# A change to a kernel

A Trainium2 kernel in raw Bass. Each change is traced through the code before it is run; then its result is given, and at the end why.

## The inputs

From the reference program:

~~~python
D_MODEL = 1024
BATCH = 1
SEQ = 128
DEPTH = 2
DEC_BATCH = 1
DEC_SEQ = 512
PAST_LEN = 256
GRID_W = 64
Q_BLOCK = 128
ROPE_THETA = 10000.0
EPS = 1e-6
N_MOD = 6
HEAD_DIM = 64
MIX_W = D_MODEL
MLA_HEADS = 6
MLA_NOPE = 32
MLA_ROPE = 32
MLA_V = 64
KV_RANK = 128
GQA_HEADS = 6
GQA_KV_HEADS = 2
GQA_GROUP = GQA_HEADS // GQA_KV_HEADS
DIFF_HEADS = 4
DIFF_QK = 32
DIFF_V = 64
MLA_W = MLA_HEADS * MLA_V
GQA_W = GQA_HEADS * HEAD_DIM
DIFF_W = DIFF_HEADS * DIFF_V
IN_SIZES = (MLA_HEADS * (MLA_NOPE + MLA_ROPE), KV_RANK, MLA_ROPE,
            GQA_HEADS * HEAD_DIM, GQA_KV_HEADS * HEAD_DIM, GQA_KV_HEADS * HEAD_DIM,
            DIFF_HEADS * 2 * DIFF_QK, DIFF_HEADS * 2 * DIFF_QK, DIFF_HEADS * DIFF_V)
IN_COLS = sum(IN_SIZES)
N_GROUPS = 4
EXPERTS_PER_GROUP = 4
N_EXPERTS = N_GROUPS * EXPERTS_PER_GROUP
TOP_K = 2
D_FF_EXPERT = 256
kernel_name = 'hybrid_diffusion_prefix_trunk_step'
~~~

The reference program's inputs, by name, type and shape:

~~~text
x_prompt: float32 [1, 128, 1024]
x_sample: float32 [1, 512, 1024]
c: float32 [1, 1024]
cache_mla_ckv: float32 [1, 2, 256, 128]
cache_mla_krope: float32 [1, 2, 256, 32]
cache_gqa_k: float32 [1, 2, 256, 2, 64]
cache_gqa_v: float32 [1, 2, 256, 2, 64]
cache_diff_k: float32 [1, 2, 256, 4, 2, 32]
cache_diff_v: float32 [1, 2, 256, 4, 64]
c_ctx: float32 [1024]
norm1_g: float32 [2, 1024]
norm2_g: float32 [2, 1024]
w_mod: float32 [2, 1024, 6144]
b_mod: float32 [2, 6144]
w_in: float32 [2, 1024, 1952]
mla_kv_norm_g: float32 [2, 128]
mla_w_uk: float32 [2, 128, 6, 32]
mla_w_uv: float32 [2, 128, 6, 64]
gqa_q_norm_g: float32 [2, 64]
gqa_k_norm_g: float32 [2, 64]
diff_lambda: float32 [2, 4, 32]
diff_norm_g: float32 [2, 64]
w_out: float32 [2, 1024, 1024]
moe_w_group: float32 [2, 1024, 4]
moe_b_group: float32 [2, 4]
moe_w_router: float32 [2, 1024, 16]
moe_b_router: float32 [2, 16]
moe_w_gate: float32 [2, 16, 1024, 256]
moe_w_up: float32 [2, 16, 1024, 256]
moe_w_down: float32 [2, 16, 256, 1024]
final_norm_g: float32 [1024]
~~~

## The kernel

This version passes the check below. Parts that the changes do not touch are left out, as marked.

~~~python
from contextlib import ExitStack, nullcontext
import numpy as np
import concourse.bass as bass
from concourse import mybir
F32 = mybir.dt.float32
I32 = mybir.dt.int32
ALU = mybir.AluOpType
ACT = mybir.ActivationFunctionType
AX = mybir.AxisListType
P = 128
D = 1024
KC = D // P
DEPTH = 2
T_CTX, T_LAT, PAST = 128, 512, 256
NT = (T_CTX + T_LAT) // P
EPS = 1e-6
GRID_W = 64
ROPE_THETA = 10000.0
RANK = 128
HM, HG, GKV, GJ, HD = 6, 6, 2, 3, 4
FF = 256
NE, NGRP, EPG = 16, 4, 4
BLK = [(0, 512), (512, 928), (928, 1440), (1440, 1952)]
N_PAIR = 2 * NT * P
N_ET = (N_PAIR + NE * (P - 1)) // P
N_SLOT = N_ET * P
MIN_ET = -(-N_PAIR // P)
N_SMALL_IN = 18
NU = 2 + NT
KCOL = [0, 128, 768, 256, 384, 512, 640]
SEEN = [0, 1, 3, 4, 5, 6]
KEYS = NU * P
N_UNIT = HM + HG + 2 * HD
def score_map(h):
    if h < HM:
        return h // 2, h % 2, h // 2, h * 64, 64 ** -0.5
    if h < HM + HG:
        j, g = divmod(h - HM, GKV)
        return 3 + j, g, 3, 384 + g * 64, 64 ** -0.5
    m = h - HM - HG
    return 6 + m // 4, m % 4, 4 + m // 4, 512 + (m // 2) * 64, 32 ** -0.5
def out_column(h):
    if h < HM:
        return h * 64
    if h < HM + HG:
        j, g = divmod(h - HM, GKV)
        return 384 + (g * GJ + j) * 64
    return 768 + ((h - HM - HG) // 2) * 64
MAPS_OF_BLOCK = [[h for h in range(N_UNIT) if score_map(h)[0] == b] for b in range(8)]
WO_COLS = [(0, 384), (384, 768), (768, 1024)]
RING = 4
N_MOD = 12
MOD_MID = 6
def ring_uses():
    uses = [("mod", 0, j) for j in range(N_MOD)]
    for l in range(DEPTH):
        uses += [("in", l, b) for b in range(len(BLK))]
        uses += [("out", l, b) for b in range(len(WO_COLS))]
        if l + 1 < DEPTH:
            uses += [("mod", l + 1, j) for j in range(MOD_MID)]
        uses += [("moe", l, i) for i in range(N_ET)]
        if l + 1 < DEPTH:
            uses += [("mod", l + 1, j) for j in range(MOD_MID, N_MOD)]
    return uses
USES = ring_uses()
USE_AT = {u: g for g, u in enumerate(USES)}
USE_CUM = [16 * sum(u[0] != "moe" for u in USES[g % RING:g + 1:RING]) for g in range(len(USES))]
def trunk(nc, a, o):
    def scratch(name, shape, dt=F32):
        return nc.dram_tensor(name, shape, dt).ap()
    mod_rows = scratch("mod_rows", (DEPTH, 2, 6 * D))
    h_rows = scratch("h_rows", (NT * P, D))
    slot_token = scratch("slot_token", (N_SLOT, 1), I32)
    y_rows = scratch("y_rows", (N_SLOT, D))
    ctx = ExitStack()
    with ctx:
        def sb(name, cols, dt=F32):
            return ctx.enter_context(nc.sbuf_tensor(name, [P, cols], dt))
        def sem(name):
            return ctx.enter_context(nc.semaphore(name))
# ... lines 81 to 90 left out
        tri = sb("tri", P)
        rope = sb("rope", NT * 96)
        kv_g = sb("kv_g", RANK)
        qn_g = sb("qn_g", 64)
# ... lines 95 to 102 left out
        wuv = sb("wuv", 384)
        cond = sb("cond", KC * 2)
        cond_e = sb("cond_e", KC * 2)
        silu_c = sb("silu_c", KC * 2)
        modrow = sb("modrow", 2 * 512)
        modcol = sb("modcol", 2 * 2 * KC)
        small = sb("small", 160)
        negh = sb("negh", 16)
        desc = sb("desc", 4)
        k128 = sb("k128", NT)
# ... lines 113 to 117 left out
        slots_i = sb("slots_i", 2 * NT, I32)
        idx = sb("idx", N_ET, I32)
        experts_i = sb("experts_i", N_ET + 1, I32)
        ps = ctx.enter_context(nc.psum_tensor("ps", [P, 8, 512], F32))
        x_t = [x[:, t * D:(t + 1) * D] for t in range(NT)]
        hT = hT_region[:].rearrange("p (c n) -> p c n", c=KC)
        slot = [ring[:, s * 4096:(s + 1) * 4096] for s in range(RING)]
        kT = arena[:, 0:6 * KEYS].rearrange("p (j n) -> p j n", j=6)
        V0 = 6 * KEYS
        V = arena[:, V0:V0 + NU * 768].rearrange("p (u n) -> p u n", u=NU)
# ... lines 128 to 171 left out
        def mod_row(j):
            q, k = divmod(j % 8, 2)
            return modrow[32 * q:32 * q + 2, k * 512:(k + 1) * 512]
        mod_c = modcol[:].rearrange("p (j k c) -> p j k c", j=2, k=2)
        silu_v = silu_c[:].rearrange("p (k c) -> p k c", k=2)
        w_landed = [sem(f"w_landed{s}") for s in range(RING)]
        wgu_landed = [[sem(f"wgu_landed{l}_{s}") for s in range(RING)] for l in range(DEPTH)]
        wd_landed = [[sem(f"wd_landed{l}_{s}") for s in range(2)] for l in range(DEPTH)]
        s_setup_dma = sem("s_setup_dma")
        s_small = sem("s_small")
        s_vcache = sem("s_vcache")
        s_cond = sem("s_cond")
        s_modbias = sem("s_modbias")
        s_rowout = [sem(f"s_rowout{s}") for s in range(3)]
        s_modcol = sem("s_modcol")
# ... lines 187 to 190 left out
        s_scatter = sem("s_scatter")
        s_idx = sem("s_idx")
        s_hg = [[sem(f"s_hg{l}_{s}") for s in range(2)] for l in range(DEPTH)]
        s_yout = [[sem(f"s_yout{l}_{s}") for s in range(2)] for l in range(DEPTH)]
# ... lines 195 to 243 left out
        h2_ready = sem("h2_ready")
        h2T_done = sem("h2T_done")
        h2T_evac_d = sem("h2T_evac_d")
        h2T_evac_a = sem("h2T_evac_a")
        rt_done = sem("rt_done")
        lg_ready = sem("lg_ready")
        r_sub = sem("r_sub")
        r_exp = sem("r_exp")
        r_mask = sem("r_mask")
        r_count = sem("r_count")
        slots_ready = sem("slots_ready")
        experts_ready = sem("experts_ready")
        gt_done = [sem(f"gt_done{l}") for l in range(DEPTH)]
        gt_evac_d = [sem(f"gt_evac_d{l}") for l in range(DEPTH)]
        gt_evac_a = [sem(f"gt_evac_a{l}") for l in range(DEPTH)]
        gu_done = [sem(f"gu_done{l}") for l in range(DEPTH)]
        sig_done = [sem(f"sig_done{l}") for l in range(DEPTH)]
        hid_ready = [sem(f"hid_ready{l}") for l in range(DEPTH)]
        ht_done = [sem(f"ht_done{l}") for l in range(DEPTH)]
        ht_evac = [sem(f"ht_evac{l}") for l in range(DEPTH)]
        dn_done = [sem(f"dn_done{l}") for l in range(DEPTH)]
        y_evac_d = [sem(f"y_evac_d{l}") for l in range(DEPTH)]
        y_evac_a = [sem(f"y_evac_a{l}") for l in range(DEPTH)]
        y1_ready = sem("y1_ready")
        f_ss = sem("f_ss")
        f_rs = sem("f_rs")
        f_out = sem("f_out")
        N_Q = NT * 8
        N_S = NT * N_UNIT
        N_S5 = (NT - 1) * N_UNIT
        block = ctx.enter_context(nc.Block())
        def row_b(v, n, parts=P):
            return v.unsqueeze(0).to_broadcast([parts, n])
        def key_norm_rows(pool, l, t, rsqrt):
            pool.wait_ge(ss9_ready, l * NT + t + 1)
            rsqrt(rs9, ss9, 9).then_inc(rs9_ready, 1)
            if t == 0:
                pool.wait_ge(k_ready, l * NT + 1)
                pool.wait_ge(z_used_a, l * 3 * NT + 3)
                kb = k_view[0]
                for dst, src in (
                        (o["new_mla_ckv"][0, l], kb[:, 0:128]),
                        (o["new_mla_krope"][0, l], kb[:, 160:192]),
                        (o["new_gqa_k"][0, l].rearrange("s g n -> s (g n)"), kb[:, 256:384]),
                        (o["new_diff_k"][0, l].rearrange("s h k n -> s (h k n)"), kb[:, 384:640]),
                        (o["new_gqa_v"][0, l].rearrange("s g n -> s (g n)"), V[:, 2, 384:512]),
                        (o["new_diff_v"][0, l].rearrange("s h n -> s (h n)"), V[:, 2, 512:768])):
                    pool.dma_start(dst, src).then_inc(s_ctxout, 16)
        def y_copy_a(act, l, i):
            with if_used(act, i):
                act.wait_ge(dn_done[l], i + 1)
                y_buffer_free(act, l, i)
                act.activation(y_out[i % 2][:, 512:1024], ps[:, 6, :], ACT.Copy).then_inc(y_evac_a[l], 1)
        def y_buffer_free(eng, l, i):
            if i >= 2:
                eng.wait_ge(s_yout[l][i % 2], 16 * (i // 2))
        tiles_used = {}
        def load_tiles_used(eng, l):
            eng.wait_ge(experts_ready, l + 1)
            tiles_used[eng] = eng.value_load(experts_i[0:1, N_ET:N_ET + 1], min_val=MIN_ET, max_val=N_ET)
        def if_used(eng, i):
            return eng.If(tiles_used[eng] > i) if i >= MIN_ET else nullcontext()
        RT = [0]
        def rt(n, base=work):
            v = base[:, RT[0]:RT[0] + n]
            RT[0] += n
            return v
        def v3(v, n):
            return v.rearrange("p (t n) -> p t n", n=n)
        def v4(v):
            return v.rearrange("p (t g e) -> p t g e", t=NT, g=NGRP)
        r_gm, r_gs, r_gex, r_gtop = rt(5), rt(20), rt(20), rt(5)
        r_t1, r_t2, r_t3, r_og = rt(20), rt(20), rt(5), rt(20)
        r_sel, r_es, r_m1, r_m2, r_o1, r_o2 = rt(80), rt(20), rt(5), rt(5), rt(20), rt(20)
        r_es2, r_d, r_ex2, r_den = rt(20), rt(5), rt(5), rt(5)
        r_O1, r_O2, r_M = rt(80), rt(80), rt(80)
        r_cn, r_rank, r_big, r_add = rt(80), rt(80), rt(400), rt(80)
        r_c, r_nt, r_incl, r_excl = rt(16), rt(16), rt(16), rt(16)
        r_sl, r_ex = rt(10), rt(N_ET)
        assert RT[0] <= 2048
        @block.sync
        def _(sp):
            def slot_free(g):
                uk, ul, ui = USES[g - RING]
                if uk == "mod":
                    sp.wait_ge(mod_done, ul * N_MOD + ui + 1)
                elif uk == "in":
                    sp.wait_ge(z_done, ul * 4 * NT + 4 * (NT - 1) + ui + 1)
                elif uk == "out":
                    sp.wait_ge(wo_done, ul * 15 + 3 * (NT - 1) + ui + 1)
                elif USES[g][0] == "moe":
                    sp.wait_ge(gu_done[ul], ui + 1)
                else:
                    for tile in range(ui % RING, ui + 1, RING):
                        if tile >= MIN_ET - RING:
                            with if_used(sp, tile):
                                sp.wait_ge(gu_done[ul], tile + 1)
            for g, (kind, l, i) in enumerate(USES):
                if kind == "moe" and i == 0:
                    load_tiles_used(sp, l)
                to = slot[g % RING]
                if kind == "moe":
                    with if_used(sp, i):
                        e = sp.snap(l * NE + sp.value_load(experts_i[0:1, i:i + 1], min_val=0, max_val=NE - 1))
                        slot_free(g)
                        dst = to.rearrange("p (c k n) -> p c k n", c=KC, k=2)
                        for k, name in enumerate(("moe_w_gate", "moe_w_up")):
                            sp.dma_start(dst[:, :, k, :],
                                         a[name].rearrange("l e (p c) f -> (l e) p c f", c=KC)[e]
                                         ).then_inc(wgu_landed[l][i % RING], 16)
                        if i >= 2:
                            sp.wait_ge(dn_done[l], i - 1)
                        else:
                            sp.wait_ge(wo_done, l * 15 + 15)
                        sp.dma_start(w_dn[i % 2].rearrange("p (c n) -> p c n", c=2),
                                     a["moe_w_down"].rearrange("l e (p c) n -> (l e) p c n", c=2)[e]
                                     ).then_inc(wd_landed[l][i % 2], 16)
                    continue
                if g >= RING:
                    slot_free(g)
                name, (c0, c1) = {"mod": ("w_mod", (i * 512, (i + 1) * 512)), "in": ("w_in", BLK[min(i, 3)]),
                                  "out": ("w_out", WO_COLS[min(i, 2)])}[kind]
                sp.dma_start(to[:, 0:KC * (c1 - c0)].rearrange("p (c n) -> p c n", c=KC),
                             a[name][l].rearrange("(p c) n -> p c n", c=KC)[:, :, c0:c1]
                             ).then_inc(w_landed[g % RING], 16)
        @block.gpsimd
        def _(pool):
            dma = pool.dma_start
            dma(x_t[0], a["x_prompt"][0]).then_inc(s_setup_dma, 16)
            dma(x[:, D:].rearrange("p (t n) -> p t n", t=NT - 1),
                a["x_sample"][0].rearrange("(t p) n -> p t n", p=P)).then_inc(s_setup_dma, 16)
            for l in range(DEPTH):
                for k in range(2):
                    dma(mod_rows[l, k], a["b_mod"][l]).then_inc(s_modbias, 16)
            dma(rope[:].rearrange("p (t n) -> p t n", t=NT),
                a["rope_table"].rearrange("(t p) n -> p t n", p=P)).then_inc(s_setup_dma, 16)
            for v in (ident[:], wuk[:], qz[:], k_tok[:], idx[:]):
                pool.memset(v, 0.0 if v is not None and v.dtype == F32 else 0)
            pool.memset(tri[:], 1.0)
            pool.memset(ones[:], 1.0)
            pool.memset(le[:], 1.0)
            pool.memset(lt[:], 1.0)
            pool.memset(negh[:], -0.5)
            pool.memset(inv9[:, 0:1], 1.0 / RANK)
            pool.memset(inv9[:, 1:9], 1.0 / 64)
            pool.iota(desc[:], pattern=[[-1, 4]], base=4, channel_multiplier=0,
                      allow_small_or_imprecise_dtypes=True)
            pool.iota(k128[:], pattern=[[P, NT]], base=0, channel_multiplier=0,
                      allow_small_or_imprecise_dtypes=True)
            pool.iota(iota_t[:], pattern=[[1, N_ET]], base=0, channel_multiplier=0,
                      allow_small_or_imprecise_dtypes=True)
            pool.iota(tok_id[:], pattern=[[P, NT]], base=0, channel_multiplier=1)
            pool.drain()
            pool.affine_select(out=ident[:], in_=ident[:], compare_op=ALU.not_equal, fill=1.0, base=0,
                               pattern=[[-1, P]], channel_multiplier=1)
            pool.affine_select(out=tri[:], in_=tri[:], compare_op=ALU.is_gt, fill=0.0, base=0,
                               pattern=[[1, P]], channel_multiplier=-1)
            pool.affine_select(out=lt[:], in_=lt[:], compare_op=ALU.is_gt, fill=0.0, base=0,
                               pattern=[[1, NT], [-1, NT]], channel_multiplier=0)
            pool.affine_select(out=le[:], in_=le[:], compare_op=ALU.is_ge, fill=0.0, base=0,
                               pattern=[[1, NE], [-1, NE]], channel_multiplier=0)
            dma(slot_token.rearrange("(p i) one -> p (i one)", p=P), idx[:]).then_inc(s_setup_dma, 16)
            pool.drain()
            pool.sem_inc(c_const, 1)
            def rsqrt(out, v, n):
                pool.tensor_scalar(v, v, EPS, None, ALU.add)
                pool.drain()
                return pool.tensor_tensor(out, v, negh[:, 0:n], ALU.pow)
            def mod_store(l, j):
                pool.wait_ge(mod_evac, l * N_MOD + j + 1)
                dma(mod_rows[l, :, j * 512:(j + 1) * 512], mod_row(j), accum_op=ALU.add
                    ).then_inc(s_rowout[j // 4], 16)
            def mod_columns(l):
                pool.wait_ge(s_rowout[0], 64 * (l + 1))
                if l >= 1:
                    pool.wait_ge(hT_evac, l * 2 * NT + 1)
                for k in range(2):
                    dma(mod_c[:, :, k, :],
                        mod_rows[l, k, 0:2 * D].rearrange("(j p c) -> p j c", j=2, c=KC)
                        ).then_inc(s_modcol, 16)
            def small_in(l):
                return [
                    (kv_g[:], row_b(a["mla_kv_norm_g"][l], RANK)),
                    (qn_g[:], row_b(a["gqa_q_norm_g"][l], 64)),
                    (kn_g[:], row_b(a["gqa_k_norm_g"][l], 64)),
                    (df_g[:], row_b(a["diff_norm_g"][l], 64)),
                    (lam_in[:], row_b(a["diff_lambda"].rearrange("l a b -> l (a b)")[l], 128)),
                    (lconst[:], row_b(a["layer_consts"][l], 8)),
                    (n1col[:], a["norm1_g"].rearrange("l (p c) -> l p c", c=KC)[l]),
                    (w_rt[:].rearrange("p (c n) -> p c n", c=KC)[:, :, 0:4],
                     a["moe_w_group"].rearrange("l (p c) n -> l p c n", c=KC)[l]),
                    (w_rt[:].rearrange("p (c n) -> p c n", c=KC)[:, :, 4:20],
# ... lines 436 to 451 left out
            def small_loads(l, k0, k1):
                for dst, src in small_in(l)[k0:k1]:
                    dma(dst, src).then_inc(s_small, 16)
            def value_loads(l):
                pool.wait_ge(x_ready, l * NT + NT)
                dma(V[:, 0:2, 384:512], a["cache_gqa_v"][0, l].rearrange("(b p) g n -> p b (g n)", p=P)
                    ).then_inc(s_vcache, 16)
                dma(V[:, 0:2, 512:768], a["cache_diff_v"][0, l].rearrange("(b p) h n -> p b (h n)", p=P)
                    ).then_inc(s_vcache, 16)
            def norm1_root(l, t):
                pool.wait_ge(ss1_ready, l * NT + t + 1)
                rsqrt(rs1[:, t:t + 1], ss1[:, t:t + 1], 1).then_inc(rs1_ready, 1)
            small_loads(0, 0, N_SMALL_IN)
            value_loads(0)
            pool.wait_ge(s_modbias, 64)
            for l in range(DEPTH):
                if l == 0:
                    for j in range(N_MOD):
                        mod_store(0, j)
                        if j == 3:
                            mod_columns(0)
                        if j >= N_MOD - 3 and j < N_MOD - 1:
                            norm1_root(0, j - (N_MOD - 3))
                for t in range(NT):
# ... lines 476 to 480 left out
                if l == 0:
                    dma(y_rows[MIN_ET * P:, :].rearrange("(i p) n -> p i n", p=P),
                        x_t[0].unsqueeze(1).to_broadcast([P, N_ET - MIN_ET, D])).then_inc(s_fill, 16)
                for t in range(NT):
                    pool.wait_ge(ss4_ready, l * NT + t + 1)
                    rsqrt(rs4, ss4, 4).then_inc(rs4_ready, 1)
                for k in range(3):
                    pool.wait_ge(s_rowout[k], 64 * (l + 1))
                dma(gate1c, row_b(mod_rows[l, 0, 2 * D:3 * D], D)).then_inc(s_gate1, 16)
                pool.wait_ge(pv_done, l * N_S + N_S)
                pool.wait_ge(s_ctxout, l * 96 + 96)
                dma(gate1l, row_b(mod_rows[l, 1, 2 * D:3 * D], D)).then_inc(s_gate1, 16)
                def rows(dst, j):
                    for k in range(2):
                        dma(dst[:, k, :], row_b(mod_rows[l, k, j * D:(j + 1) * D], D)
                            ).then_inc(s_bcast, 16)
                rows(a2b, 4)
                rows(b2b, 3)
                rows(gate2b, 5)
                dma(gain_b, row_b(a["norm2_g"][l], D)).then_inc(s_bcast, 16)
                for t in range(NT):
                    pool.wait_ge(ss2_ready, l * NT + t + 1)
                    rsqrt(rs2[:, t:t + 1], ss2[:, t:t + 1], 1).then_inc(rs2_ready, 1)
                    pool.wait_ge(h2_ready, l * NT + t + 1)
                    dma(h_rows[t * P:(t + 1) * P, :], h2).then_inc(s_hout, 16)
                if l + 1 < DEPTH:
                    mod_store(l + 1, 0)
                pool.wait_ge(slots_ready, l + 1)
                for k in range(2):
                    for t in range(NT):
                        c = k * NT + t
                        pool.indirect_dma_start(
                            out=slot_token, out_offset=bass.IndirectOffsetOnAxis(ap=slots_i[:, c:c + 1], axis=0),
                            in_=tok_id[:, t:t + 1], in_offset=None).then_inc(s_scatter, 16)
                pool.wait_ge(s_scatter, l * 160 + 160)
                dma(idx[:], slot_token.rearrange("(i p) one -> p (i one)", p=P), allow_slow_non_contiguous=True).then_inc(s_idx, 16)
                pool.wait_ge(s_idx, l * 16 + 16)
                pool.wait_ge(s_hout, l * 80 + 80)
                if l == 0:
                    pool.wait_ge(s_fill, 16)
                def y_store(i):
                    with if_used(pool, i):
                        pool.wait_ge(y_evac_d[l], i + 1)
                        pool.wait_ge(y_evac_a[l], i + 1)
                        dma(y_rows[i * P:(i + 1) * P, :], y_out[i % 2]).then_inc(s_yout[l][i % 2], 16)
                load_tiles_used(pool, l)
                for i in range(N_ET):
                    with if_used(pool, i):
# ... lines 529 to 532 left out
                        pool.indirect_dma_start(
                            out=hg[i % 2], out_offset=None, in_=h_rows,
                            in_offset=bass.IndirectOffsetOnAxis(ap=idx[:, i:i + 1], axis=0)
                        ).then_inc(s_hg[l][i % 2], 16)
                    if i >= 2:
                        y_store(i - 2)
                    if i == 1 and l + 1 < DEPTH:
                        for j in range(1, MOD_MID):
                            mod_store(l + 1, j)
                        mod_columns(l + 1)
                    if 3 <= i < 9 and l + 1 < DEPTH:
                        small_loads(l + 1, 3 * (i - 3), 3 * (i - 2))
                y_store(N_ET - 2)
# ... lines 546 to 549 left out
                for t in range(NT):
                    for k in range(2):
                        pool.indirect_dma_start(
                            out=y_in[t][k], out_offset=None, in_=y_rows,
                            in_offset=bass.IndirectOffsetOnAxis(ap=slots_i[:, k * NT + t:k * NT + t + 1], axis=0)
                        ).then_inc(s_yin[t], 16)
                if l + 1 < DEPTH:
                    norm1_root(l + 1, 0)
                    for j in range(MOD_MID, N_MOD - 2):
                        mod_store(l + 1, j)
                    norm1_root(l + 1, 1)
                    value_loads(l + 1)
                    for j in range(N_MOD - 2, N_MOD):
                        mod_store(l + 1, j)
            def y_leaves(t):
                pool.wait_ge(f_out, t + 1)
                dst = o["y_prompt"][0] if t == 0 else o["y_sample"][0, (t - 1) * P:t * P, :]
                dma(dst, x_t[t]).then_inc(s_final, 16)
            dma(gain_b, row_b(a["final_norm_g"], D)).then_inc(s_final, 16)
            for t in range(NT):
                pool.wait_ge(f_ss, t + 1)
                rsqrt(rsf[:, t:t + 1], ssf[:, t:t + 1], 1).then_inc(f_rs, 1)
                if t >= 1:
                    y_leaves(t - 1)
            y_leaves(NT - 1)
            pool.wait_ge(s_final, 16 * (NT + 1))
            pool.wait_ge(s_ctxout, DEPTH * 96)
        @block.scalar
        def _(act):
            for k, src in enumerate((a["c_ctx"], a["c"][0])):
                act.dma_start(cond[:, k * KC:(k + 1) * KC], src.rearrange("(p c) -> p c", c=KC)).then_inc(s_cond, 16)
            act.wait_ge(s_cond, 32)
            act.activation(cond_e[:], cond[:], ACT.Exp, scale=-1.0).then_inc(c_e, 1)
            def mod_copy(l, j):
                act.wait_ge(mod_done, l * N_MOD + j + 1)
                if j >= 8:
                    act.wait_ge(s_rowout[0], 64 * (l + 1))
                elif l >= 1:
                    act.wait_ge(s_rowout[j // 4], 64 * l)
                    act.wait_ge(s_rowout[2], 64 * l)
                act.activation(mod_row(j), ps[0:2, 2 + j % 2, :], ACT.Copy).then_inc(mod_evac, 1)
            def norm1_sums(l, t):
                act.wait_ge(x_ready, l * NT + t + 1)
                if t >= 2:
                    act.wait_ge(hT_done, l * 2 * NT + 2 * (t - 1))
                act.activation(xn[t % 2], x_t[t], ACT.Square, scale=D ** -0.5,
                               accum_out=ss1[:, t:t + 1]).then_inc(ss1_ready, 1)
            for j in range(N_MOD):
                mod_copy(0, j)
                if j in (3, 4):
                    norm1_sums(0, j - 3)
            def final_sums(t):
                act.wait_ge(x_ready, DEPTH * NT + t + 1)
                act.activation(work[:, 1024 * (t % 2):1024 * (t % 2 + 1)], x_t[t], ACT.Square, scale=D ** -0.5,
                               accum_out=ssf[:, t:t + 1]).then_inc(f_ss, 1)
                act.drain()
            for l in range(DEPTH):
                def hT_copy(t):
                    act.wait_ge(hT_done, l * 2 * NT + 2 * t + 2)
                    act.wait_ge(a1_ready, l + 1)
                    for q in range(4):
                        c = 4 + q
                        k = min(t, 1)
                        last = act.activation(hT[:, c, t * P:(t + 1) * P], ps[:, 7, q * P:(q + 1) * P],
                                              ACT.Identity, bias=mod_c[:, 0, k, c:c + 1],
                                              scale=mod_c[:, 1, k, c:c + 1])
                    last.then_inc(hT_evac, 1)
                def z_copies(t):
                    act.wait_ge(z_used_d, l * 4 * NT + 4 * t + 1)
                    act.activation(q_tok[t][:, 0:384].rearrange("p (h n) -> p h n", h=HM)[:, :, 0:32],
                                   ps[:, 0, 0:384].rearrange("p (h n) -> p h n", h=HM)[:, :, 0:32],
                                   ACT.Copy).then_inc(z_used_a, 1)
                    act.wait_ge(z_used_d, l * 4 * NT + 4 * t + 3)
                    act.activation(V[:, 2 + t, 384:512], ps[:, 2, 128:256], ACT.Copy).then_inc(z_used_a, 1)
                    act.wait_ge(z_used_d, l * 4 * NT + 4 * t + 4)
                    act.activation(V[:, 2 + t, 512:768], ps[:, 3, 256:512], ACT.Copy).then_inc(z_used_a, 1)
                def key_copies_a(u):
                    act.wait_ge(k1_done, l * NU + u + 1)
                    act.wait_ge(k2_done, l * NU + u + 1)
                    act.activation(ckvT[:], ps[:, 4, 0:128], ACT.Copy)
                    act.activation(kT[:, 3:6, KCOL[u]:KCOL[u] + P],
                                   ps[:, 4, 128:512].rearrange("p (j n) -> p j n", j=3),
                                   ACT.Copy).then_inc(kA_evac, 1)
                def key_copies_b(u):
                    act.wait_ge(k2_done, l * NU + u + 2)
                    act.activation(kT[:, 0:3, KCOL[u]:KCOL[u] + P],
                                   ps[:, 5, 0:384].rearrange("p (j n) -> p j n", j=3), ACT.Copy)
                    act.activation(V[:, u, 0:384], ps[:, 6, 0:384], ACT.Copy).then_inc(kB_evac, 1)
# ... lines 638 to 656 left out
                def query_copies(gb):
                    b = gb % 8
                    act.wait_ge(qt_done, l * N_Q + gb + 1)
                    src = ps[:, 7, (gb % 2) * P:(gb % 2 + 1) * P]
                    if b < 6:
                        act.activation(pair_q[b % 2][1][64:128, :], src[64:128, :], ACT.Copy).then_inc(qz_a, 1)
                    else:
                        act.activation(quad_q[b % 2][2][64:96, :], src[64:96, :], ACT.Copy)
                        act.activation(quad_q[b % 2][3][96:128, :], src[96:128, :], ACT.Copy).then_inc(qz_a, 1)
                def probs(n):
                    t, h = divmod(n, N_UNIT)
# ... lines 668 to 681 left out
                def probsT(n):
                    if n < N_UNIT:
                        return
                    act.wait_ge(pt5_done, l * N_S5 + n - N_UNIT + 1)
                    act.wait_ge(pv_done, l * N_S + n - 1)
                    act.activation(prT[n % 2][:, 384:768], ps[:, 5, 0:384], ACT.Copy).then_inc(pt5_evac, 1)
# ... lines 688 to 701 left out
                def oT_copy(t):
                    act.wait_ge(oT_done, l * 2 * NT + 2 * t + 2)
                    act.activation(hT[:, 4:8, t * P:(t + 1) * P],
                                   ps[:, 5, :].rearrange("p (c n) -> p c n", c=4), ACT.Copy).then_inc(oT_evac_a, 1)
                def norm2_sums(t):
                    act.wait_ge(xo_done, l * 15 + 3 * t + 3)
                    if t >= 1:
                        act.wait_ge(h2T_done, l * 2 * NT + 2 * t)
                        act.wait_ge(s_hout, l * 80 + 16 * t)
                    act.activation(h2, x_t[t], ACT.Square, scale=D ** -0.5,
                                   accum_out=ss2[:, t:t + 1]).then_inc(ss2_ready, 1)
                def h2T_copy(t):
                    act.wait_ge(h2T_done, l * 2 * NT + 2 * t + 2)
                    if t >= 1:
                        act.wait_ge(rt_done, l * NT + t)
                    act.activation(h2T[:, 4:8, :], ps[:, 7, :].rearrange("p (c n) -> p c n", c=4),
                                   ACT.Copy).then_inc(h2T_evac_a, 1)
# ... lines 719 to 747 left out
                def scale_first(t):
                    act.wait_ge(s_yin[t], l * 32 + 32)
                    act.activation(y_in[t][0], y_in[t][0], ACT.Copy, scale=rout_w[:, t:t + 1]).then_inc(y1_ready, 1)
# ... lines 751 to 770 left out
        def _(dve):
            tt, ts, stt, cp = dve.tensor_tensor, dve.tensor_scalar, dve.scalar_tensor_tensor, dve.tensor_copy
            red = dve.tensor_reduce
            dve.wait_ge(c_e, 1)
            ts(cond_e[:], cond_e[:], 1.0, None, ALU.add)
            dve.drain()
            dve.reciprocal(cond_e[:], cond_e[:])
            dve.drain()
            tt(silu_c[:], cond[:], cond_e[:], ALU.mult).then_inc(c_cond, 1)
            dve.wait_ge(c_const, 1)
            dve.wait_ge(s_setup_dma, 64)
            dve.sem_inc(x_ready, NT)
            dve.sem_inc(o_evac, 1)
            def final_scale(t):
                dve.wait_ge(s_final, 16)
                dve.wait_ge(f_rs, t + 1)
                stt(x_t[t], x_t[t], rsf[:, t:t + 1], gain_b, ALU.mult, ALU.mult).then_inc(f_out, 1)
            for l in range(DEPTH):
                dve.wait_ge(s_modcol, l * 32 + 32)
# ... lines 790 to 793 left out
                def norm_x(t):
                    dve.wait_ge(rs1_ready, l * NT + t + 1)
                    ts(xn[t % 2], x_t[t], rs1[:, t:t + 1], None, ALU.mult).then_inc(xn_ready, 1)
                def hT_copy(t):
                    dve.wait_ge(hT_done, l * 2 * NT + 2 * t + 1)
                    for c in range(4):
                        k = min(t, 1)
                        last = ts(hT[:, c, t * P:(t + 1) * P], ps[:, 7, c * P:(c + 1) * P],
                                  mod_c[:, 1, k, c:c + 1], mod_c[:, 0, k, c:c + 1], ALU.mult, ALU.add)
                    last.then_inc(hT_evac, 1)
                def rotate(t, src, H, w, outs):
# ... lines 805 to 807 left out
                    C = rope_c[:, 0:n].rearrange("p (h k w) -> p h k w", h=H, k=2)
                    S = rope_s[:, 0:n].rearrange("p (h k w) -> p h k w", h=H, k=2)
# ... lines 810 to 904 left out
                def query_copies(gb):
                    b = gb % 8
                    dve.wait_ge(qt_done, l * N_Q + gb + 1)
                    src = ps[:, 7, (gb % 2) * P:(gb % 2 + 1) * P]
                    if b < 6:
                        cp(pair_q[b % 2][0][0:64, :], src[0:64, :]).then_inc(qz_d, 1)
                    else:
                        cp(quad_q[b % 2][0][0:32, :], src[0:32, :])
                        cp(quad_q[b % 2][1][32:64, :], src[32:64, :]).then_inc(qz_d, 1)
                def row_max(n):
                    t, h = divmod(n, N_UNIT)
# ... lines 916 to 926 left out
                def probsT(n):
                    dve.wait_ge(pt4_done, l * N_S + n + 1)
                    if n >= 2:
                        dve.wait_ge(pv_done, l * N_S + n - 1)
                    w = P if n < N_UNIT else 384
                    cp(prT[n % 2][:, 0:w], ps[:, 4, 0:w]).then_inc(pt4_evac, 1)
                def head_out(n):
# ... lines 934 to 941 left out
                    O = ps[:, 6, (n % 2) * 64:(n % 2 + 1) * 64]
# ... lines 943 to 948 left out
                    else:
                        ts(dst, O, r, None, ALU.mult).then_inc(o_evac, 1)
                        if m >= 0:
                            dve.drain()
                def diff_sums(t):
                    od = q_tok[t][:, 768:1024]
                    sq = k_tok[:, 256:512]
                    tt(sq, od, od, ALU.mult)
                    dve.drain()
                    red(ss4, sq.rearrange("p (h n) -> p h n", h=HD), AX.X, ALU.add)
                    dve.drain()
                    ts(ss4, ss4, 1.0 / 64, None, ALU.mult).then_inc(ss4_ready, 1)
                def diff_norm(t):
                    od = q_tok[t][:, 768:1024].rearrange("p (h n) -> p h n", h=HD)
                    dve.wait_ge(rs4_ready, l * NT + t + 1)
                    tt(od, od, rs4.unsqueeze(2).to_broadcast([P, HD, 64]), ALU.mult)
                    dve.drain()
                    tt(od, od, df_g[:].unsqueeze(1).to_broadcast([P, HD, 64]), ALU.mult).then_inc(o_ready, 1)
# ... lines 967 to 986 left out
                def oT_copy(t):
                    dve.wait_ge(oT_done, l * 2 * NT + 2 * t + 1)
                    cp(hT[:, 0:4, t * P:(t + 1) * P],
                       ps[:, 4, :].rearrange("p (c n) -> p c n", c=4)).then_inc(oT_evac_d, 1)
                def x_add(t, b):
                    c0, c1 = WO_COLS[b]
                    n = 3 * t + b
                    if n == 0:
                        dve.wait_ge(s_gate1, (l + 1) * 32)
                        dve.wait_ge(s_fill, 16)
                    dve.wait_ge(wo_done, l * 15 + n + 1)
                    tt(xo_tmp[:, 0:c1 - c0], ps[:, n % 4, 0:c1 - c0], (gate1l if t else gate1c)[:, c0:c1], ALU.mult)
                    dve.drain()
                    tt(x_t[t][:, c0:c1], x_t[t][:, c0:c1], xo_tmp[:, 0:c1 - c0], ALU.add).then_inc(xo_done, 1)
                    dve.drain()
                def mixer_in(t):
                    k = min(t, 1)
                    if t == 0:
                        dve.wait_ge(s_bcast, (l + 1) * (16 * 7))
                        for q in range(2):
                            stt(a2b[:, q, :], a2b[:, q, :], 1.0, gain_b, ALU.add, ALU.mult)
                        dve.drain()
                    dve.wait_ge(rs2_ready, l * NT + t + 1)
                    stt(h2, x_t[t], rs2[:, t:t + 1], a2b[:, k, :], ALU.mult, ALU.mult)
                    dve.drain()
                    tt(h2, h2, b2b[:, k, :], ALU.add).then_inc(h2_ready, 1)
                def h2T_copy(t):
                    dve.wait_ge(h2T_done, l * 2 * NT + 2 * t + 1)
                    if t >= 1:
                        dve.wait_ge(rt_done, l * NT + t)
                    cp(h2T[:, 0:4, :], ps[:, 6, :].rearrange("p (c n) -> p c n", c=4)).then_inc(h2T_evac_d, 1)
                def logits_in(t):
                    dve.wait_ge(rt_done, l * NT + t + 1)
                    tt(logits[:, t, :], ps[:, 6, 0:20], b_rt[:], ALU.add).then_inc(lg_ready, 1)
# ... lines 1021 to 1036 left out
                G, E = logits[:, :, 0:4], logits[:, :, 4:20]
                def bc(v, n):
                    return v.unsqueeze(2).to_broadcast([P, NT, n])
                def first_of(vals, top, out):
                    tt(v3(r_t1, 4), vals, bc(top, 4), ALU.is_equal)
                    dve.drain()
                    tt(v3(r_t2, 4), v3(r_t1, 4), desc[:].unsqueeze(1).to_broadcast([P, NT, 4]), ALU.mult)
                    dve.drain()
                    red(r_t3, v3(r_t2, 4), AX.X, ALU.max)
                    dve.drain()
                    tt(v3(out, 4), v3(r_t2, 4), bc(r_t3, 4), ALU.is_equal)
                    dve.drain()
# ... lines 1049 to 1114 left out
                dve.drain()
                ts(experts_i[0:1, 0:N_ET], r_ex[0:1, :], float(NE - 1), None, ALU.min).then_inc(experts_ready, 1)
                tt(r_O1, r_O1, r_rank, ALU.mult)
                tt(r_O2, r_O2, r_rank, ALU.mult)
# ... lines 1119 to 1123 left out
                def rows_in(i):
                    with if_used(dve, i):
                        dve.wait_ge(gt_done[l], i + 1)
                        if i >= 2:
                            dve.wait_ge(gu_done[l], i - 1)
                        cp(hgT[i % 2][:, 0:4, :], ps[:, 0, :].rearrange("p (c n) -> p c n", c=4)).then_inc(gt_evac_d[l], 1)
                def hidden(i):
                    with if_used(dve, i):
                        G_ = ps[:, 2 + i % 2, :]
# ... lines 1133 to 1142 left out
                def hiddenT(i):
                    with if_used(dve, i):
                        dve.wait_ge(ht_done[l], i + 1)
                        if i >= 2:
                            dve.wait_ge(dn_done[l], i - 1)
                        cp(hidT[i % 2], ps[:, 4, 0:FF].rearrange("p (c n) -> p c n", c=2)).then_inc(ht_evac[l], 1)
                def y_copy(i):
                    with if_used(dve, i):
                        dve.wait_ge(dn_done[l], i + 1)
                        y_buffer_free(dve, l, i)
                        cp(y_out[i % 2][:, 0:512], ps[:, 5, :]).then_inc(y_evac_d[l], 1)
# ... lines 1154 to 1164 left out
                for t in range(NT):
# ... lines 1166 to 1171 left out
                    dve.drain()
                    tt(x_t[t], x_t[t], y1, ALU.add).then_inc(x_ready, 1)
                    dve.drain()
                    if l == DEPTH - 1 and t >= 2:
# ... lines 1176 to 1179 left out
        def _(pe):
            mm = pe.matmul
            def tr(out, in_):
                return pe.transpose(out, in_, ident[:])
# ... lines 1184 to 1188 left out
            def mod_chunk(l, j):
                g = USE_AT["mod", l, j]
                pe.wait_ge(w_landed[g % RING], USE_CUM[g])
                if l * N_MOD + j >= 1:
                    pe.wait_ge(mod_evac, max(l * N_MOD + j - 1, 1))
                w = slot[g % RING].rearrange("p (c n) -> p c n", c=KC)
                for c in range(KC):
                    last = mm(ps[0:2, 2 + j % 2, :], silu_v[:, :, c], w[:, c, :],
                              start=(c == 0), stop=(c == KC - 1))
                last.then_inc(mod_done, 1)
# ... lines 1199 to 1201 left out
            for l in range(DEPTH):
                w_slots = {}
                def landed(kind, i):
                    g = USE_AT[kind, l, i]
                    pe.wait_ge(w_landed[g % RING], USE_CUM[g])
                    return slot[g % RING]
                def hT_round(t, r):
                    pe.wait_ge(xn_ready, l * NT + t + 1)
                    pe.wait_ge(hT_evac, l * 2 * NT + 2 * t + r + 1)
                    for q in range(4):
                        last = tr(ps[:, 7, q * P:(q + 1) * P], xn[t % 2][:, 4 * r + q:D:KC])
                    last.then_inc(hT_done, 1)
# ... lines 1214 to 1230 left out
                def keys1(u):
                    kt = k_view[u % 2]
                    if u < 2:
                        pe.wait_ge(s_small, (l + 1) * (16 * N_SMALL_IN))
                    else:
                        pe.wait_ge(k_ready, l * NT + u - 1)
                    pe.wait_ge(kA_evac, l * NU + u + 1)
                    tr(ps[:, 4, 0:128], kt[:, 0:128])
                    tr(ps[:, 4, 128:256], kt[:, 256:384])
                    tr(ps[:, 4, 256:384], kt[:, 384:512])
                    tr(ps[:, 4, 384:512], kt[:, 512:640]).then_inc(k1_done, 1)
                def keys2(u):
                    kt = k_view[u % 2]
                    pe.wait_ge(kA_evac, l * NU + u + 2)
                    pe.wait_ge(kB_evac, l * NU + u + 1)
                    for j in range(3):
                        mm(ps[:, 5, j * P:(j + 1) * P], wuk[:, j * P:(j + 1) * P], ckvT[:], start=True, stop=False)
                        mm(ps[:, 5, j * P:(j + 1) * P], kt[:, 128:256], ident[:], start=False, stop=True)
                    mm(ps[:, 6, 0:384], ckvT[:], wuv[:], start=True, stop=True).then_inc(k2_done, 1)
# ... lines 1250 to 1269 left out
                def query_block(gb):
                    t, b = divmod(gb, 8)
                    if gb == 0:
                        pe.wait_ge(k_ready, l * NT + NT)
                        pe.wait_ge(z_used_a, (l + 1) * (3 * NT))
                        pe.wait_ge(hT_evac, (l + 1) * (2 * NT) + 1)
                    if gb >= 1:
                        pe.wait_ge(qz_d, l * N_Q + gb)
                        pe.wait_ge(qz_a, l * N_Q + gb)
                    tr(ps[:, 7, (gb % 2) * P:(gb % 2 + 1) * P],
                       q_tok[t][:, b * P:(b + 1) * P]).then_inc(qt_done, 1)
# ... lines 1281 to 1343 left out
                def oT_round(t, r):
                    pe.wait_ge(o_ready, l * NT + t + 1)
                    if t >= 1:
                        pe.wait_ge((oT_evac_d, oT_evac_a)[r], l * NT + t)
                    else:
                        pe.wait_ge(pt4_evac, l * N_S + N_S)
                        pe.wait_ge(pt5_evac, l * N_S5 + N_S5)
                    for q in range(4):
                        last = tr(ps[:, 4 + r, q * P:(q + 1) * P], q_tok[t][:, 4 * r + q:D:KC])
                    last.then_inc(oT_done, 1)
# ... lines 1354 to 1382 left out
                def router(t):
                    pe.wait_ge(h2T_evac_d, l * NT + t + 1)
                    pe.wait_ge(h2T_evac_a, l * NT + t + 1)
                    w = w_rt[:].rearrange("p (c n) -> p c n", c=KC)
                    for c in range(KC):
                        last = mm(ps[:, 6, 0:20], h2T[:, c, :], w[:, c, :], start=(c == 0), stop=(c == KC - 1))
                    last.then_inc(rt_done, 1)
# ... lines 1390 to 1412 left out
                def rows_T(i):
                    with if_used(pe, i):
                        pe.wait_ge(s_hg[l][i % 2], 16 * (i // 2 + 1))
                        if i >= 1:
                            pe.wait_ge(gt_evac_d[l], i)
                            pe.wait_ge(gt_evac_a[l], i)
                        else:
                            pe.wait_ge(xo_done, l * 15 + 15)
                        for c in range(KC):
                            last = tr(ps[:, c // 4, (c % 4) * P:(c % 4 + 1) * P], hg[i % 2][:, c:D:KC])
                        last.then_inc(gt_done[l], 1)
# ... lines 1424 to 1437 left out
                def hidden_T(i):
                    with if_used(pe, i):
                        pe.wait_ge(hid_ready[l], i + 1)
                        if i >= 1:
                            pe.wait_ge(ht_evac[l], i)
                        for c in range(2):
                            last = tr(ps[:, 4, c * P:(c + 1) * P], hid[i % 2][:, c:FF:2])
                        last.then_inc(ht_done[l], 1)
# ... lines 1446 to 1475 left out
_INS = ['x_prompt', 'x_sample', 'c', 'cache_mla_ckv', 'cache_mla_krope', 'cache_gqa_k', 'cache_gqa_v',
# ... lines 1477 to 1480 left out
_OUTS = [('y_prompt', (1, T_CTX, D)), ('y_sample', (1, T_LAT, D)),
# ... lines 1482 to 1497 left out
def _layer_consts():
    out = np.zeros((DEPTH, 8), np.float32)
    for i in range(DEPTH):
        lam_init = 0.8 - 0.6 * float(np.exp(-0.3 * i))
        out[i, 0], out[i, 1] = lam_init, 1.0 - lam_init
    return out
def kernel(**inputs):
# ... lines 1505 to 1511 left out
    for name, v in given.items():
        arrays[f"in_{name}"] = v
        a[name] = nc.dram_tensor(f"in_{name}", v.shape, mybir.dt.from_np(v.dtype), kind="ExternalInput").ap()
    for name, shape in _OUTS:
        o[name] = nc.dram_tensor(f"out_{name}", shape, F32, kind="ExternalOutput").ap()
# ... lines 1517 to 1520 left out
~~~

## The check

Each version is built for the chip and then run in the instruction-level simulator with its race detector on. The run must end, and the outputs must be finite and agree with the reference within bounds. A version can fail by a data race, a semaphore race, a deadlock, NaN or inf, wrong values, a read of memory that it has not written, or a refusal by the build. The simulator fills memory that was never written with NaN and refuses most reads of bytes that still belong to an earlier tile. The race detector takes semaphore waits and drains, with what follows from them, as order. Queue order serves between TensorE's matmuls and transposes, except in the row-tile case below; on another engine it does not order a compute instruction's write after an earlier compute instruction's read, whatever the distance. It also counts as data races, when nothing orders them, two engines on one PSUM bank and 32-partition quadrant, reads included; two matmuls from different row tiles of one tiling mode into one bank and quadrant; and two Pool instructions in which different Q7 cores both read or both write the same 16 partitions, the cores being counted from each operand's start partition. A wait on an engine's compute instruction covers its earlier compute instructions. Most reads of SBUF or PSUM bytes last written under another tensor's name are refused, padding included.

## Change 1, to the kernel above

~~~diff
--- before.py
+++ after.py
@@ -323,6 +323,8 @@
         assert RT[0] <= 2048
         @block.sync
         def _(sp):
+            for k, src in enumerate((a["c_ctx"], a["c"][0])):
+                sp.dma_start(cond[:, k * KC:(k + 1) * KC], src.rearrange("(p c) -> p c", c=KC)).then_inc(s_cond, 16)
             def slot_free(g):
                 uk, ul, ui = USES[g - RING]
                 if uk == "mod":
@@ -341,6 +343,8 @@
             for g, (kind, l, i) in enumerate(USES):
                 if kind == "moe" and i == 0:
                     load_tiles_used(sp, l)
+                if kind == "moe" and i == 1:
+                    sp.wait_ge(s_idx, l * 16 + 16)
                 to = slot[g % RING]
                 if kind == "moe":
                     with if_used(sp, i):
@@ -369,14 +373,6 @@
         @block.gpsimd
         def _(pool):
             dma = pool.dma_start
-            dma(x_t[0], a["x_prompt"][0]).then_inc(s_setup_dma, 16)
-            dma(x[:, D:].rearrange("p (t n) -> p t n", t=NT - 1),
-                a["x_sample"][0].rearrange("(t p) n -> p t n", p=P)).then_inc(s_setup_dma, 16)
-            for l in range(DEPTH):
-                for k in range(2):
-                    dma(mod_rows[l, k], a["b_mod"][l]).then_inc(s_modbias, 16)
-            dma(rope[:].rearrange("p (t n) -> p t n", t=NT),
-                a["rope_table"].rearrange("(t p) n -> p t n", p=P)).then_inc(s_setup_dma, 16)
             for v in (ident[:], wuk[:], qz[:], k_tok[:], idx[:]):
                 pool.memset(v, 0.0 if v is not None and v.dtype == F32 else 0)
             pool.memset(tri[:], 1.0)
@@ -402,13 +398,19 @@
                                pattern=[[1, NT], [-1, NT]], channel_multiplier=0)
             pool.affine_select(out=le[:], in_=le[:], compare_op=ALU.is_ge, fill=0.0, base=0,
                                pattern=[[1, NE], [-1, NE]], channel_multiplier=0)
-            dma(slot_token.rearrange("(p i) one -> p (i one)", p=P), idx[:]).then_inc(s_setup_dma, 16)
             pool.drain()
             pool.sem_inc(c_const, 1)
+            dma(x_t[0], a["x_prompt"][0]).then_inc(s_setup_dma, 16)
+            dma(x[:, D:].rearrange("p (t n) -> p t n", t=NT - 1),
+                a["x_sample"][0].rearrange("(t p) n -> p t n", p=P)).then_inc(s_setup_dma, 16)
+            for l in range(DEPTH):
+                for k in range(2):
+                    dma(mod_rows[l, k], a["b_mod"][l]).then_inc(s_modbias, 16)
+            dma(rope[:].rearrange("p (t n) -> p t n", t=NT),
+                a["rope_table"].rearrange("(t p) n -> p t n", p=P)).then_inc(s_setup_dma, 16)
+            dma(slot_token.rearrange("(p i) one -> p (i one)", p=P), idx[:]).then_inc(s_setup_dma, 16)
             def rsqrt(out, v, n):
-                pool.tensor_scalar(v, v, EPS, None, ALU.add)
-                pool.drain()
-                return pool.tensor_tensor(out, v, negh[:, 0:n], ALU.pow)
+                return pool.tensor_scalar(out, v, EPS, -0.5, ALU.add, ALU.pow)
             def mod_store(l, j):
                 pool.wait_ge(mod_evac, l * N_MOD + j + 1)
                 dma(mod_rows[l, :, j * 512:(j + 1) * 512], mod_row(j), accum_op=ALU.add
@@ -576,8 +578,6 @@
             pool.wait_ge(s_ctxout, DEPTH * 96)
         @block.scalar
         def _(act):
-            for k, src in enumerate((a["c_ctx"], a["c"][0])):
-                act.dma_start(cond[:, k * KC:(k + 1) * KC], src.rearrange("(p c) -> p c", c=KC)).then_inc(s_cond, 16)
             act.wait_ge(s_cond, 32)
             act.activation(cond_e[:], cond[:], ACT.Exp, scale=-1.0).then_inc(c_e, 1)
             def mod_copy(l, j):
~~~

### Trace

1. Hunks in order.
 - Sync queue: the two `cond` loads, each `.then_inc(s_cond, 16)`, now open this queue.
 - Weight loop: `sp.wait_ge(s_idx, l * 16 + 16)` is added at `kind == "moe" and i == 1`.
 - Pool start: the loads of `x_t[0]`, the rest of `x`, four `mod_rows` rows and `rope` leave the top.
 - Pool, after `pool.sem_inc(c_const, 1)`: those loads and the `slot_token` store reappear there.
 - `rsqrt`: add, drain and `tensor_tensor` pow become one `tensor_scalar(out, v, EPS, -0.5, ALU.add, ALU.pow)`.
 - Scalar queue: the two `cond` loads leave.

2. Does anyone read `cond` too early? Two DMAs of 16 give 32, and `act.wait_ge(s_cond, 32)` stands before the Exp. VectorE waits `c_e` 1, which the Exp raises, then reads `cond`. The Trainium skill says the full count means all data landed. SP may issue a plain HWDGE copy, as ScalarE may. Columns 0-7 and 8-15 are disjoint. Closed.

3. Can the `s_idx` wait close a cycle? Numbering at l=0: mod 0-11, in 12-15, out 16-18, mod(1,0..5) 19-24, moe 0 at 25 (slot 1). With N_PAIR=1280, N_ET=3312//128=25 and MIN_ET=10. When SP stands at moe 1 (use 26), uses up to 25 are issued. `s_idx` needs Pool to pass `mod_store(1, 0)`, that is `mod_evac` >= 13, whose weights are use 19, already issued. It then needs `slots_ready` 1, the 10 scatters (160) and the index load.

4. Could something on that path need moe 1's weights? Pool's first `hg` gather is issued after its own `s_idx` wait, and `rows_T(0)` waits `s_hg[0][0]` >= 16, so no tile row can reach TensorE before the index load. Issuing moe 0 needs `slot_free(25)`: mod(1,2), `mod_done` >= 15, and `wo_done` 15. SP passes both before the new wait. Chunk 2 needs use 21 and `mod_evac` >= 13, neither fed by moe 1. The body of `gate_up` and some lines before `slots_ready` are left out; no printed line links them back.

5. Middle trips i=2..24 have no new wait. At l=1, moe 0 is use 63 (mod(1,6..11) 50-55, in 56-59, out 60-62). `mod_store(l + 1, 0)` is skipped, SP waits 32, and Pool reaches it through `slots_ready` 2 and scatter count 320. No cycle appears there either.

6. Can different increments meet the new wait? There is one 16-step DMA per layer. The second follows `slots_ready` 2, which follows layer 1's projections. Their weights SP issues only after passing the first wait. At value 16 only the first DMA can have counted. No semaphore race.

7. Setup count: `x_t[0]`, rest of `x`, `rope`, `slot_token` make 4*16=64, matching `dve.wait_ge(s_setup_dma, 64)`, from which `x_ready` follows. The bias rows give 64 on `s_modbias`, waited before any `mod_store`. `c_const` now rises before these DMAs are issued, but the waits on `s_setup_dma` and `s_modbias` cover them.

8. Is `idx` zero when stored to `slot_token`? Its memset precedes two `pool.drain()` lines. The later overwrite of `idx` and the scatters into `slot_token` follow `slots_ready`, hence VectorE's wait for 64.

9. `rsqrt` operands: `ts(..., scale, bias, ALU.mult, ALU.add)` confirms the argument order, so the result is (v+EPS)^-0.5, the old value. The operands are the same SBUF views, with no PSUM; both ALU operations already ran on Pool, though pow as a second operation is new. `negh` merely becomes unused.

10. What did the removed drain protect? Mainly v's write before its read, and there is no intermediate write now. Repeated writes of `rs4`: Pool signals `rs4_ready`, VectorE's `diff_norm` reads it, and the next write waits `ss4_ready`. The exact call order is left out, but a VectorE read left unordered there would not have been ordered by a Pool drain either. `rs1`, `rs2` and `rsf` use one column per t.

11. Does anyone need v with EPS added? The visible uses of `ss1`, `ss2`, `ss4`, `ssf` produce sums for `rsqrt` only. `ss9`'s producer is left out. Pool's read still precedes its `rs*_ready` increment, so later rewrites of the sums stay ordered. All these operands start at partition 0 in every instruction, so no Q7 core crosses slices.

12. Weighing: no fault was found. The riskiest additions are SP's `s_idx` wait, closed by use 19 lying before 26 and by `rows_T(0)` depending on the index load, and the fused add/pow on Pool. The forecast is a pass, with slight doubt over the fused form and the unprinted lines.

Verdict before the run: it passes the check (chance of passing: 88 in 100).

### Result

The version was refused by the build.

~~~text
AssertionError: tensor_scalar on nc.gpsimd: op0=add and op1=pow must each be one of bypass, add, subtract, mult, max, min, is_equal, is_gt, is_ge, is_le, is_lt, the Pool engine's TENSOR_SCALAR op set (neuron-cc: NCC_IXCG966 "Instruction engine check failed (Pool)"; a bit-vector op pair is a Vector-engine-only form there, NCC_IBIR766). not_equal and the bit-vector ops run on nc.vector.tensor_scalar; divide, pow, mod and abs_max on neither engine's tensor_scalar
  line 373, in trunk: @block.gpsimd
  line 476, in _: norm1_root(0, j - (N_MOD - 3))
  line 465, in norm1_root: rsqrt(rs1[:, t:t + 1], ss1[:, t:t + 1], 1).then_inc(rs1_ready, 1)
  line 413, in rsqrt: return pool.tensor_scalar(out, v, EPS, -0.5, ALU.add, ALU.pow)
~~~

## Trying a fix

The build refuses `tensor_scalar` on `nc.gpsimd` because op1=pow is outside Pool's TENSOR_SCALAR op set; op0=add belongs to it. Line 413 is the fused `return` in `rsqrt`, which the change introduced, and line 465 in `norm1_root` is the first call to reach it, from line 476. Step 9 saw that pow already ran on Pool but missed that it ran through `tensor_tensor`, with `negh` as exponents, so that use vouches for no `tensor_scalar`. The message bars pow from VectorE's `tensor_scalar` too. A repair that stays on Pool must keep the add, order its write before the power, and take the power by `tensor_tensor`. All the root calls share `rsqrt`, `key_norm_rows` through its argument, so its body is the one place to mend. No other printed Pool line uses `tensor_scalar`.

~~~diff
--- before.py
+++ after.py
@@ -411,5 +411,7 @@
             dma(slot_token.rearrange("(p i) one -> p (i one)", p=P), idx[:]).then_inc(s_setup_dma, 16)
             def rsqrt(out, v, n):
-                return pool.tensor_scalar(out, v, EPS, -0.5, ALU.add, ALU.pow)
+                pool.tensor_scalar(v, v, EPS, None, ALU.add)
+                pool.drain()
+                return pool.tensor_tensor(out, v, negh[:, 0:n], ALU.pow)
             def mod_store(l, j):
                 pool.wait_ge(mod_evac, l * N_MOD + j + 1)
~~~

The three lines are the accepted form of the kernel before the change: add is in Pool's set, the drain orders the write of `v` before its read, and the memset of `negh` still precedes two drains. The moved setup loads, the `cond` loads on SP and the `s_idx` wait stay. The refusal came before any run, so a deadlock or race in those could still show; the counts 64, 32 and 16 per layer and the acyclic path to `s_idx` speak against it. Chance of passing: 90 in 100.

The patched version passed the check.

The run confirms that restoring the three lines of `rsqrt` cures the refusal, and that the moved setup loads, the `cond` loads on SP and the `s_idx` wait pass together; no run tested them singly, and the patched version was not run on a chip. It gives up the fused root and the removal of its drain. That `key_norm_rows` receives this `rsqrt` is likely only, since its call is left out. The acyclic path to `s_idx` also rests partly on left-out lines, among them some before `slots_ready`; there only the run bears it out.

## Why change 1 failed

Whether an ALU op is allowed depends on the instruction and engine that carry it. By the message, Pool's `tensor_scalar` has its own op set, and pow lies outside it as first operation or second. Before the change, that instruction carried only the add of `EPS`; pow went through `tensor_tensor`, and the drain between them ordered the write of `v` before its read.

On a chip. The build refuses this version, so no program exists and nothing reaches a chip.

The trace in hindsight. Step 9 went wrong in taking this as cover for the fused call: "both ALU operations already ran on Pool, though pow as a second operation is new." It tested argument order, value and where the operands lie, not the op set of the instruction. The `ts(..., ALU.mult, ALU.add)` call it cited is VectorE's and shows nothing of Pool's op set. Step 12 named the fused form as a slight doubt and still forecast a pass.

The printed code gave a warning. The passing kernel fills a whole tile, `pool.memset(negh[:], -0.5)`, to hand `ALU.pow` a tensor exponent, while the add beside it takes the immediate `EPS`. No `tensor_scalar` printed in that kernel uses pow on any engine. That hints at the restriction; the exact op set is in the message.

The closures of steps 2, 3 and 7, on `s_cond`, the `s_idx` wait and the setup count of 64, agree with the printed lines, and the patched version keeps those edits.

To carry over. When a change gives an ALU op to another instruction or another engine, check the op against the set that this instruction allows on that engine. The same op in a `tensor_tensor` on the engine proves nothing for `tensor_scalar`; by the message, pow is in neither Pool's nor VectorE's `tensor_scalar` set.
